# A change to a kernel

A Trainium2 kernel in Tile. Each change is traced through the code before it is run; then its result is given, and at the end why.

## The inputs

From the reference program:

~~~python
D_MODEL = 1024
BATCH = 1
SEQ = 256
DEPTH = 1
CTX_LEN = 256
GRID_W = 64
D_MIX = 1024
HEAD_DIM = 64
N_Q_HEADS = 8
N_KV_HEADS = 2
Q_PER_KV = N_Q_HEADS // N_KV_HEADS
D_ATTN = N_Q_HEADS * HEAD_DIM
D_KV = N_KV_HEADS * HEAD_DIM
N_GM_GROUPS = 8
GM_GROUP_DIM = 64
D_GM = N_GM_GROUPS * GM_GROUP_DIM
CHUNK = 128
Q_BLOCK = 128
D_IN = D_ATTN + 2 * D_KV + 2 * D_GM
ROPE_THETA = 10000.0
N_EXPERTS = 16
CAPACITY_FACTOR = 2
EXPERT_FF = 2048
EPS = 1e-6
DEPTH_2 = 2
MIX_W = 512
N_BRANCH = 4
SWA_HEADS = 8
SWA_KV_HEADS = 2
SWA_WINDOW = 128
CONV_K = 3
NSA_HEADS = 8
NSA_KV_HEADS = 2
CMP_BLOCK = 32
CMP_STRIDE = 16
CMP_HIDDEN = 256
SEL_BLOCK = 64
SEL_TOPK = 16
NSA_WINDOW = 512
RET_HEADS = 4
RET_QK_DIM = 64
RET_V_DIM = 128
RET_CHUNK = 128
ROPE_BASE = 10000.0
D_FF = 2816
SWA_Q = SWA_HEADS * HEAD_DIM
SWA_KV = SWA_KV_HEADS * HEAD_DIM
NSA_Q = NSA_HEADS * HEAD_DIM
NSA_KV = NSA_KV_HEADS * HEAD_DIM
RET_QK = RET_HEADS * RET_QK_DIM
RET_V = RET_HEADS * RET_V_DIM
def setup_inputs(seed=0):
    out = dict(first_inputs(seed))
    for name, value in second_inputs(seed + 1).items():
        if name != "x":
            out[name + "_2"] = value
    return out
def setup_inputs(seed=0):
    import zlib
    import numpy as np
    out = dict(_drawn_inputs(seed))
    spreads = {}
    factors = {'q_gain': 8.0,
     'k_gain': 8.0,
     'ffn1_norm_2': 3.608,
     'merge_gate_bias_2': 8.0,
     'swa_q_gain_2': 23.153,
     'swa_k_gain_2': 80.776,
     'swa_sinks_2': 200.0,
     'nsa_q_gain_2': 67.173,
     'nsa_k_gain_2': 65.395,
     'cmp_pos_k_2': 24.534,
     'cmp_pos_v_2': 40.875,
     'ret_norm_gain_2': 23.028,
     'ffn2_norm_2': 5.539}
    for name, (base, spread) in spreads.items():
        noise = np.random.default_rng([zlib.crc32(name.encode()), seed]).standard_normal(out[name].shape)
        drawn = base * np.exp(spread * noise) if base else spread * noise
        out[name] = __import__('jax').numpy.asarray(drawn.astype(out[name].dtype))
    for name, factor in factors.items():
        out[name] = (out[name] * factor).astype(out[name].dtype)
    return out
~~~

## The kernel

This version passes the check below. Parts that the changes do not touch are left out, as marked.

~~~python
from collections import deque
from contextlib import ExitStack, contextmanager
import numpy as np
import concourse.bacc as bacc
import concourse.bass as bass
import concourse.tile as tile
from concourse import mybir
from concourse.bass_utils import run_bass_kernel_spmd
from collections import deque
F32 = mybir.dt.float32
F32R = mybir.dt.float32r
BF16 = mybir.dt.bfloat16
# ... lines 13 to 17 left out
EPS = 1e-6
NEG = -1e30
class Event:
    def __init__(self):
        self.t = None
class Sched:
    def __init__(self):
        self.now = 0.0
        self.tasks = []
        self.n = 0
    def spawn(self, gen, prio=0):
        done = Event()
        self.n += 1
        self.tasks.append([prio, self.n, self.now, None, gen, done])
        self.tasks.sort(key=lambda t: t[:2])
        return done
    def fire(self, ev, delay=0.0):
        ev.t = self.now + delay
# ... lines 36 to 41 left out
    def run(self):
        while self.tasks:
            best, soon = None, None
            for t in self.tasks:
                r = self._ready(t)
                if r is None:
                    continue
                if r <= self.now:
                    best = t
                    break
                soon = r if soon is None else min(soon, r)
            if best is None:
                assert soon is not None, "strands wait for each other"
                self.now = soon
                continue
            try:
                y = next(best[4])
            except StopIteration:
                self.tasks.remove(best)
                self.fire(best[5])
                continue
            if isinstance(y, Event):
                best[3], best[2] = y, self.now
            else:
                best[3], best[2] = None, self.now + y
class Core:
    def __init__(self, ctx, tc, A):
        self.tc, self.nc, self.A = tc, tc.nc, A
        self.S = Sched()
# ... lines 71 to 73 left out
        self.raw = P("raw", 4)
# ... lines 75 to 82 left out
    def psum(self, **kw):
        self.n_psum += 1
        with ExitStack() as c:
            for n, b in kw.items():
                setattr(self, n, c.enter_context(self.tc.tile_pool(name=f"{n}{self.n_psum}", bufs=b, space=PSUM,
                                                                             reuse_waits="tile")))
            yield
    n_psum = 0
    def bank(self, pool=None):
        return (pool or self.acc).tile([128, 512], F32, name="bank")
    def mm(self, out, lhsT, rhs, start, stop, **kw):
        n = rhs.free_size()
        m = lhsT.free_size()
        d = rhs.dtype
        if d == F32:
            c = max(4 * n, 2 * m) / 2.4
        elif d == F32R:
            c = max(n, 2 * m) / 2.4
        else:
            c = max(n, m) / 2.4
        self.S.now += c
        return self.nc.tensor.matmul(out, lhsT, rhs, start=start, stop=stop, **kw)
# ... lines 105 to 109 left out
    def tp(self, out, x):
        k = x.shape[0]
        self.S.now += 60
        self.nc.tensor.transpose(out, x, self.ident[0:k, 0:k])
    def split(self, full, hi, lo):
        self.nc.scalar.copy(hi, full)
        self.nc.vector.tensor_tensor(lo, full, hi.bitcast(F32), ALU.subtract)
    def rsqrt(self, E, out, v):
        p, n = out.shape
        t = self.sm.tile([128, 16], F32, name="rs_t")[0:p, 0:n]
        u = self.sm.tile([128, 16], F32, name="rs_u")[0:p, 0:n]
        def square():
            if n == 1 and E is self.nc.vector:
                E.scalar_tensor_tensor(t, out, v, out, ALU.mult, ALU.mult)
            else:
                E.tensor_tensor(t, out, out, ALU.mult)
                E.tensor_tensor(t, t, v, ALU.mult)
        E.tensor_scalar(out.bitcast(I32), v.bitcast(I32), -0.5, float(0x5F1FFFF9), ALU.mult, ALU.add)
        square()
        E.tensor_scalar(t, t, -0.703952253, 0.703952253 * 2.38924456, ALU.mult, ALU.add)
        E.tensor_tensor(out, out, t, ALU.mult)
        square()
        E.tensor_scalar(u, t, 0.375, -1.25, ALU.mult, ALU.add)
        E.tensor_tensor(u, u, t, ALU.mult)
        E.tensor_scalar(u, u, 1.875, None, ALU.add)
        E.tensor_tensor(out, out, u, ALU.mult)
class Stream:
    RAW, LAG = 4, 1
    def __init__(self, C):
        self.C = C
        self.raws, self.pieces = [], []
        self.n_dma = self.n_split = self.n_rel = 0
        self.pos = 0
        self.last_piece = {}
        self.tiles, self.rawt, self.slot = {}, {}, {}
# ... lines 145 to 150 stand in the diff
    def piece(self, r, idx):
        self.pieces.append((r, idx))
        self.last_piece[r] = len(self.pieces) - 1
# ... lines 154 to 158 left out
    def retire(self, pool):
        self.retired.add(pool)
# ... lines 161 to 167 stand in the diff
            t = C.raw.tile([128, 2048], F32, name="raw", tag="raw")
            o, vs = 0, []
            for i, src in enumerate(self.raws[self.n_dma]):
                n = int(np.prod(src.shape[1:]))
                v = t[:, o:o + n].rearrange("p (a b) -> p a b", a=src.shape[1])
                if src.shape[0] == 64:
                    nc.sync.dma_start(v[64 * i:64 * i + 64], src)
                else:
                    nc.sync.dma_start(v, src)
                    o += n
                vs.append(v)
            self.rawt[self.n_dma] = vs
            self.n_dma += 1
    def pump(self, limit=2, lag=None):
        C, nc = self.C, self.C.nc
        self.load()
        lag = self.LAG if lag is None else lag
# ... lines 185 to 191 stand in the diff
                if len(self.slots) <= lag:
                    return
                limit -= 1
                pool = self.slots.popleft()
                self.slot[self.n_split] = pool
                s = self.rawt[r][0][idx]
                n = int(np.prod(s.shape[1:]))
# ... lines 199 to 213 stand in the diff
        for _ in range(n):
            pool = self.slot.pop(self.n_rel, None)
            if pool is not None and pool not in self.retired:
                self.slots.append(pool)
            self.n_rel += 1
        if not self.hold:
            self.pump()
class Ring:
    def __init__(self, C, pool, n):
        self.C, self.pool, self.n = C, pool, n
        self.src, self.tiles = [], {}
        self.n_dma = self.n_rel = self.pos = 0
    def add(self, *src):
        self.src.append(src)
# ... lines 228 to 230 left out
    def pump(self):
        C, nc = self.C, self.C.nc
        S = 4 + self.n
        while self.n_dma < len(self.src) and self.n_dma < self.n_rel + S:
# ... lines 235 to 249 left out
    def take(self, n=1):
        p = self.pos
        self.pos += n
        assert self.n_dma >= self.pos
        return [self.tiles.pop(i) for i in range(p, p + n)]
    def free(self, n=1):
        self.n_rel += n
        self.pump()
def consts1():
# ... lines 259 to 281 left out
    k["k_slot"] = np.broadcast_to(np.arange(32, dtype=f), (128, 32)).copy()
    return k
class Stage1:
    NE = 16
    def __init__(self, C, ctx, x):
        self.C = C
# ... lines 288 to 296 left out
        for i, n in enumerate(("c", "c_ctx", "g_mix", "g_ffn")):
# ... lines 298 to 312 left out
        ld(self.gains[:, 0], A["q_gain"].to_broadcast([128, 64]))
        ld(self.gains[:, 1], A["k_gain"].to_broadcast([128, 64]))
# ... lines 315 to 317 left out
        ld(self.vgain, A["v_gain"].to_broadcast([128, 512]))
# ... lines 319 to 326 left out
        self.slot = u.tile([128, 32], F32, name="slot")
# ... lines 328 to 334 left out
        A, R = self.C.A, self.ring
# ... lines 336 to 365 left out
        C, nc = self.C, self.C.nc
        V = nc.vector
# ... lines 368 to 380 left out
        C, nc, R = self.C, self.C.nc, self.ring
        ps = C.bank()
# ... lines 383 to 391 left out
        M = self.u.tile([128, 512], F32, name="qn", bufs=3)
# ... lines 393 to 395 left out
        C, nc = self.C, self.C.nc
# ... lines 397 to 401 left out
        V = self.C.nc.vector
# ... lines 403 to 410 left out
        C = self.C
        ps = C.tr.tile([128, 512], F32, name="tr")
# ... lines 413 to 421 left out
    def head_post(self, ps, n, b, gain, rope, dst):
        C, nc = self.C, self.C.nc
        V = nc.vector
        w = n * 64
        sq = self.t.tile([128, 512], F32, name="sq", bufs=1)
        nc.scalar.activation(sq[:, 0:w], ps, AF.Square)
        v = C.sm.tile([128, 8], F32, name="hv")[:, 0:n]
# ... lines 429 to 433 left out
        qn = self.u.tile([128, 512], F32, name="qn", bufs=3)
# ... lines 435 to 442 left out
            out = self.u.tile([128, 512], F32, name="qn", bufs=3)
# ... lines 444 to 446 left out
            t = self.t.tile([128, 512], F32, name="sq", bufs=1)[:, 0:n * 32].rearrange("p (h d) -> p h d", d=32)
# ... lines 448 to 460 left out
    def attn_job(self, b, i):
        C, nc = self.C, self.C.nc
        V = nc.vector
        sc = [C.bank(C.big) for g in range(2)]
# ... lines 465 to 468 left out
        ps = []
# ... lines 470 to 499 left out
    def main(self, x, first_ev, stream):
        C, nc, S, R = self.C, self.C.nc, self.C.S, self.ring
        V = nc.vector
# ... lines 503 to 538 left out
        for v in range(2):
            sc = s1.tile([128, 8], F32, name=f"sc{v}")
# ... lines 541 to 547 left out
        self.v = u1.tile([128, 512], F32, name="v1", bufs=1).rearrange("p (k d) -> p k d", k=4)
# ... lines 549 to 652 left out
        ps = [[C.bank(C.big) for n in range(2)] for b in range(2)]
        Y = [self.Ya, Yg]
# ... lines 655 to 673 left out
        def second(b):
# ... lines 675 to 681 left out
            for n in range(2):
                xn.append(t.tile([128, 512], F32, name=("pT", "p")[b], bufs=2 + b))
# ... lines 684 to 714 left out
        affT = u1.tile([128, 512], F32, name="v1", bufs=1)[0:16, 0:256]
# ... lines 716 to 741 left out
        pos = s1.tile([128, 2, 16], F32, name="pos")
# ... lines 743 to 762 left out
        for e in range(self.NE):
# ... lines 764 to 779 left out
            GT = t.tile([128, 512], F32, name="sq", bufs=1)[:, 0:256]
# ... lines 781 to 789 left out
            Y = C.tr.tile([128, 512], F32, name="tr")
# ... lines 791 to 852 left out
class Stage2:
    TAIL = 5
    def __init__(self, C, ctx):
        self.C = C
        nc, A = C.nc, C.A
        cst = ctx.enter_context(C.tc.tile_pool(name="cst2", bufs=1))
# ... lines 859 to 862 left out
        self.nsink = cst.tile([128, 2, 8], F32, name="nsink")
# ... lines 864 to 868 left out
        C, nc, A = self.C, self.C.nc, self.C.A
# ... lines 870 to 899 left out
        W.add_slots(ctx.enter_context(self.C.tc.tile_pool(name="whl", bufs=6, side="right", reuse_waits="tile")), 6)
    def begin(self, ctx, W):
        C, nc, A = self.C, self.C.nc, self.C.A
# ... lines 903 to 905 left out
        C.htp, C.wk = P("htp", 1), P("wk", 2)
# ... lines 907 to 909 left out
        C = self.C
# ... lines 911 to 916 left out
        C = self.C
# ... lines 918 to 923 left out
        self.C = C
# ... lines 925 to 1013 left out
        C = self.C
        return (C.htp.tile([128, 8, 256], F32R, name="hh"), C.htp.tile([128, 8, 256], F32R, name="hl"))
    def norm_blk(self, x, b, gain, h, stats=None):
        C, nc = self.C, self.C.nc
        V = nc.vector
# ... lines 1019 to 1052 left out
    def ffn(self, x, h, ev, after, retire=False):
        C, nc, W, S = self.C, self.C.nc, self.W, self.C.S
        V = nc.vector
# ... lines 1056 to 1082 left out
        done = []
        for b in range(2):
            yield ev[b]
            o = slice(b * 128, b * 128 + 128)
            for c in range(2):
                ps = C.bank()
# ... lines 1089 to 1096 left out
                done.append(S.spawn(first(ps, b, c), 0))
        for f in range(4, 22):
            ps = C.bank()
# ... lines 1100 to 1109 left out
            if f == 4:
                for e in done:
# ... lines 1112 to 1134 left out
    def nmm(self, h, w, ps, b, width, ks):
        C = self.C
        o = slice(b * 128, b * 128 + 128)
        for i, k in enumerate(ks):
            C.mm3(ps, (h[0][:, k, o], h[1][:, k, o]), [t[:, i] for t in w], k == 0, k == 7)
    KS = {256: [(0, 1, 2, 3), (4, 5, 6, 7)], 280: [(0, 1, 2), (3, 4, 5), (6, 7)]}
    def nchunk(self, h, width, post):
        C, W = self.C, self.W
        pss = [C.bank() for b in range(2)]
# ... lines 1144 to 1155 left out
    def tchunk(self, h, post):
        C, W = self.C, self.W
        ps = C.bank().rearrange("p (a b) -> p a b", a=2)
        for j in range(2):
            (w,) = W.take(1)
            for k in range(8):
                C.mm3(ps[:, j], [t[:, k] for t in w], (h[0][:, k], h[1][:, k]), k == 0, k == 7)
                if k % 4 == 3:
# ... lines 1164 to 1188 stand in the diff
        nc.scalar.copy(qT[:, :, b * 128:b * 128 + 128], t.rearrange("p (i t) -> p i t", i=4))
        yield 1000
# ... lines 1191 to 1200 stand in the diff
        yield 500
    def softmax(self, ss, p, nsink=None, factor=None, clamp=False):
        C, nc = self.C, self.C.nc
        V = nc.vector
# ... lines 1205 to 1210 stand in the diff
        if nsink is not None:
# ... lines 1212 to 1227 stand in the diff
        rd = C.sm.tile([128, 8], F32, name="rd")[:, 0:2 * R]
        V.reciprocal(rd, den)
        if factor is not None:
            rd3 = rd.rearrange("p (g r) -> p g r", g=2)
            V.tensor_tensor(rd3, rd3, factor, ALU.mult)
        for g in range(2):
            for r in range(R):
                c = slice(g * R + r, g * R + r + 1)
                V.tensor_scalar(p[:, g, r], p[:, g, r], rd[:, c], None, ALU.mult)
    def transp(self, p, n, t):
        C, nc = self.C, self.C.nc
        ps = C.tr.tile([128, 512], F32, name="tr")
        for i in range(n):
            C.tp(ps[:, i * 128:i * 128 + 128], p[:, i * 128:i * 128 + 128])
        nc.scalar.copy(t.rearrange("p a b -> p (a b)"), ps[:, 0:n * 128])
# ... lines 1243 to 1261 stand in the diff
        t = self.C.wk.tile([128, 4, 128], F32, name="pT")
        self.transp(p, n, t[:, 0:n])
        return t
    def swa_items(self, l, qT, kT, v, Y):
        C, items = self.C, []
        ns = self.nsink[:, l].rearrange("p (g i) -> p g i", g=2)
        M0, M1 = self.mask[:, 0:128], self.mask[:, 128:256]
        def item(b, ii):
# ... lines 1270 to 1300 stand in the diff
        for i in range(4):
            items.append(item(1, (i,)))
        return items
    def cmp_items(self, qT, kcT, gt, pcT):
# ... lines 1305 to 1322 stand in the diff
        M0 = self.mask[:, 0:128]
        outs = {}
        def item(b, i, ww):
            L = 128 * (b + 1)
# ... lines 1327 to 1348 stand in the diff
                        for g in range(2):
                            C.mm(o[64 * g:64 * g + 64, 0:128], v[:, kb, w, 64 * g:64 * g + 64],
                                 pT[:, (g * R + r) * (b + 1) + kb], w + kb == 0, False)
                C.S.now -= 213 * R * (b + 1)
                if ww[-1] == 1:
                    ro = slice(32 * i, 32 * i + 32)
# ... lines 1355 to 1361 stand in the diff
        for i in range(4):
            for w in range(2):
                items.append(item(1, i, (w,)))
        return items
    def compress(self, l, kk, kcT, vc):
        C, nc, A = self.C, self.C.nc, self.C.A
        V = nc.vector
        cols = self.cols[l]
        for i, n in enumerate(("cmp_wk2_2", "cmp_wv2_2")):
            nc.gpsimd.dma_start(self.cw2[:, i], A[n][l].rearrange("(c p) d -> p c d", p=128))
        w2 = self.cw2
        yield self.ev_kk
        for kv in range(2):
            for g in range(2):
                src = kk[:, 2 * kv + g].rearrange("p (n s) -> p n s", s=16)
                for half in range(2):
                    V.tensor_tensor(
                        self.cmpB[:, kv, 8 * half:8 * half + 8, 16 * g:16 * g + 15].rearrange("p a n -> p n a"),
                        src[:, half:half + 15, 0:16:2],
                        cols[:, 72 + 16 * kv + 8 * half:80 + 16 * kv + 8 * half][:, None, :].to_broadcast([128, 15, 8]),
                        ALU.add)
        C.S.fire(self.ev_B, 3000)
        yield self.ev_hid
        ps = self.hid_ps
        x = C.wk.tile([128, 256], F32, name="gate")[0:64]
# ... lines 1387 to 1397 stand in the diff
        hT = C.wk.tile([128, 2, 2, 32], F32, name="chT", bufs=1)
        nc.scalar.activation(hT.rearrange("p c k n -> p (c k n)"), tp[:, 0:128], AF.Copy, scale=0.5)
# ... lines 1400 to 1426 stand in the diff
        V.tensor_scalar(kcT, tp[:, 0:32], cols[:, 147:148], None, ALU.mult)
        yield 500
    def compress_mm(self):
        C, W = self.C, self.W
        yield self.ev_B
        self.hid_ps = C.bank()
# ... lines 1433 to 1440 left out
        C.S.fire(self.ev_hid)
    def ret_rot(self, ps, b, which, qkT):
        C, nc = self.C, self.C.nc
        V = nc.vector
        rs = []
        cos = self.rot[:, b, 0][:, None, :].to_broadcast([128, 8, 32])
        sin = self.rot[:, b, 1][:, None, :].to_broadcast([128, 8, 32])
        src = ps.rearrange("p (h e d) -> p h e d", e=2, d=32)
        rr = C.wk.tile([128, 8, 2, 32], F32, name="qn")
        t1 = C.wk.tile([128, 512], F32, name="sq")[:, 0:256].rearrange("p (h d) -> p h d", d=32)
        V.tensor_tensor(rr[:, :, 0], src[:, :, 0], cos, ALU.mult)
        V.tensor_tensor(t1, src[:, :, 1], sin, ALU.mult)
        V.tensor_tensor(rr[:, :, 0], rr[:, :, 0], t1, ALU.subtract)
        V.tensor_tensor(rr[:, :, 1], src[:, :, 0], sin, ALU.mult)
        t2 = C.wk.tile([128, 512], F32, name="sq")[:, 0:256].rearrange("p (h d) -> p h d", d=32)
# ... lines 1456 to 1462 left out
        nc.scalar.copy(qkT[:, :, b * 128:b * 128 + 128], tp.rearrange("p (w t) -> p w t", w=4))
        yield 1000
    def ret_job(self, l, qkT, v, sg, Y, evs):
        C, nc = self.C, self.C.nc
        V = nc.vector
# ... lines 1468 to 1470 left out
        att = []
# ... lines 1472 to 1478 stand in the diff
            V.tensor_tensor(a[:, 0:256], ps[:, 0:256], self.dec[:, h], ALU.mult)
            V.tensor_tensor(a[:, 256:384], ps[:, 256:384], self.dec[:, h, 0:128], ALU.mult)
            att.append(a)
            yield 1000
# ... lines 1483 to 1489 stand in the diff
                    C.mm(ps[:, h], att[h][:, 0:128], v[:, 0, e], True, True)
# ... lines 1491 to 1496 stand in the diff
                V.bn_stats(st[:, h], ps[:, h])
            for h in range(4):
                V.bn_aggr(mv[:, h], st[:, h])
            ve = C.sm.tile([128, 4], F32, name="bve")
# ... lines 1501 to 1519 stand in the diff
        a = self.ysp.tile([128, 4, 256], F32R, name="yh")
        b = self.ysp.tile([128, 4, 256], F32R, name="yl")
        return a, b
    def m4(self, dtype=F32):
        return self.mx.tile([128, 4, 256], dtype, name="m4", bufs=4)
    def mix(self, x, l, h, ev, after):
        C, nc, A, S, W = self.C, self.C.nc, self.C.A, self.C.S, self.W
        V = nc.vector
        cols = self.cols[l]
        mx = self.mx
        self.ev_kk, self.ev_B, self.ev_hid = Event(), Event(), Event()
        self.pc = [mx.tile([128, 2, 4, 32], F32, name=f"pc{b}") for b in range(2)]
        for b in range(2):
            nc.gpsimd.memset(self.pc[b][:, :, :, 16:32], 0.0)
        self.chv = mx.tile([128, 2, 4, 32], F32, name="chv")
        nc.gpsimd.memset(self.chv[:, :, :, 16:32], 0.0)
        self.cw2 = mx.tile([128, 2, 2, 64], F32, name="cw2")
        qTa, qTc, kk = self.m4(), self.m4(), self.m4()
        nc.gpsimd.memset(kk[64:128, :, 255:256], 0.0)
        kT = mx.tile([128, 2, 256], F32, name="nkT")
        v = mx.tile([128, 2, 2, 128], F32, name="nv")
        gt = mx.tile([128, 2, 8, 3], F32, name="gt")
        kcT = mx.tile([128, 32], F32, name="kcT")
        vc = mx.tile([128, 2, 64], F32, name="vc")
        pcT = [mx.tile([128, 2, 128], F32, name=f"pcT{b}") for b in range(2)]
        kTa = mx.tile([128, 256], F32, name="akT")
        va = mx.tile([128, 2, 128], F32, name="av")
        cdone = S.spawn(self.compress(l, kk, kcT, vc), 1)
        evs = []
        post = lambda gen: evs.append(S.spawn(gen, 0))
        def strand(waits, gen):
            def g():
                for e in waits:
                    yield e
                yield from gen()
            return S.spawn(g(), 2)
        def post_ak(ps, b):
            nc.scalar.copy(va[:, b], ps[:, 128:256])
# ... lines 1558 to 1560 left out
        for b in range(2):
            yield ev[b]
            ps = [C.bank() for _ in range(2)]
# ... lines 1564 to 1574 left out
        swa = strand(list(evs), lambda: self.pipe(self.swa_items(l, qTa, kTa, va, Ya)))
        evs = []
        post = lambda gen: evs.append(S.spawn(gen, 0))
        def kc_post(ps, b):
            n = C.wk.tile([128, 4, 2, 64], F32, name="qn")
            nc.scalar.copy(n, ps[:, 0:256].rearrange("p (a d) -> p a d", d=64)[:, :, None, :].to_broadcast([128, 4, 2, 64]))
# ... lines 1581 to 1586 left out
            if b == 0:
                nc.scalar.copy(kk[64:128, :, 0:127], t4[64:128, :, 1:128])
            else:
                nc.scalar.copy(kk[64:128, :, 127:255], t4[64:128])
                S.fire(self.ev_kk, 500)
            yield 1000
        def post_ks(ps, b):
            nc.scalar.copy(v[:, b, 0], ps[:, 128:256])
            post(self.k_post(ps[:, 0:128], b, kT[:, 0], cols[:, 148:149]))
        def post_kw(ps, b):
            nc.scalar.copy(v[:, b, 1], ps[:, 128:256])
            g = gt[:, b].rearrange("p a b -> p (a b)")
# ... lines 1599 to 1601 left out
        yield from self.nchunk(h, 256, lambda ps, b: post(kc_post(ps, b)))
        yield from self.nchunk(h, 512, lambda ps, b: post(self.q_post(ps, b, qTc)))
        yield from self.compress_mm()
        yield from self.nchunk(h, 256, post_ks)
        yield from self.nchunk(h, 280, post_kw)
        Yc = self.new_Y()
        nsa = strand(list(evs) + [cdone, swa], lambda: self.pipe(
            self.cmp_items(qTc, kcT, gt, pcT) + self.nsa_items(qTc, kT, v, gt, vc, pcT, Yc)))
        rqk = self.m4()
        evs = []
        yield from self.nchunk(h, 512, lambda ps, b: evs.append(S.spawn(self.ret_rot(ps, b, None, rqk), 0)))
        yield swa
        rv = self.m4().rearrange("p a b -> p (a b)").rearrange("p (a b) -> p a b", a=2)
        yield from self.nchunk(h, 512, lambda ps, b: nc.scalar.copy(rv[:, b], ps))
        macc = self.ysp.tile([128, 8, 256], F32, name="macc", bufs=1)
        yield from self.branch(h, 0, Ya, macc, cols, True)
        yield nsa
        sg = self.m4()
        for i in range(2):
            def post_dg(ps):
                t = C.wk.tile([128, 512], F32, name="sq")
# ... lines 1623 to 1626 left out
            yield from self.tchunk(h, post_dg)
        Yd = self.new_Y()
        ret = S.spawn(self.ret_job(l, rqk, rv, sg, Yd, list(evs)), 2)
        yield from self.branch(h, 2, Yc, macc, cols, False)
        yield ret
        Yb = self.new_Y()
        for i in range(2):
# ... lines 1634 to 1637 left out
            yield from self.tchunk(h, lambda ps: nc.scalar.copy(bx[:, :, 0:256], ps))
            yield from self.tchunk(h, lambda ps: V.tensor_tensor(z[:, :, 2:258], ps, bx[:, :, 0:256], ALU.mult))
# ... lines 1640 to 1648 left out
            yield from self.tchunk(h, post_bb)
        yield from self.branch(h, 3, Yd, macc, cols, False)
        yield from self.branch(h, 1, Yb, macc, cols, False, True)
        self.more.close()
# ... lines 1653 to 1659 stand in the diff
                C.mm3(ps[b][n], X, [t[:, 0, n * 512:n * 512 + 512] for t in w], k == 0, k == 7)
        K0 = 3
# ... lines 1662 to 1678 left out
    def branch(self, h, n, Y, macc, cols, first, last=False):
        C, nc, W = self.C, self.C.nc, self.W
        V = nc.vector
        if last:
            self.mhl = []
        for d2 in range(4):
            (wb,) = W.take(1)
            for j in range(2):
                dt = 2 * d2 + j
                (wg,) = W.take(1)
                ps = C.bank().rearrange("p (a b) -> p a b", a=2)
# ... lines 1690 to 1693 left out
                for k in range(4):
                    C.mm3(ps[:, 1], [t[:, k, j * 128:j * 128 + 128] for t in wb], (Y[0][:, k], Y[1][:, k]),
# ... lines 1696 to 1706 left out
                if last:
                    if dt % 4 == 0:
                        self.mhl.append((self.m4(F32R), self.m4(F32R)))
                    mh, ml = [t[:, dt % 4] for t in self.mhl[-1]]
                    nc.scalar.activation(mh, a, AF.Copy, scale=0.5)
                    V.scalar_tensor_tensor(ml, a, 0.5, mh.bitcast(F32), ALU.mult, ALU.subtract)
    def main(self, x, first_ev):
        C, S = self.C, self.C.S
        def norm_strand(b, gain, h, e, stats):
            def g():
                yield from self.norm_blk(x, b, gain, h, stats)
                S.fire(e[b])
            return g()
        def norms(gain):
            h, e = [], [Event(), Event()]
            def after(b, stats=None):
                if not h:
                    h.extend(self.new_h())
                S.spawn(norm_strand(b, gain, h, e, stats), 0)
            return after, h, e
        after, h, e = norms(self.cols[0][:, 0:8])
# ... lines 1728 to 1741 left out
        for l in range(2):
            c = self.cols[l]
# ... lines 1744 to 1750 stand in the diff
                if l == 0:
                    after, h2, e2 = norms(self.cols[1][:, 0:8])
                else:
                    after, h2, e2 = self.final, None, None
                yield from self.ffn(x, h, e, after)
            h, e = h2, e2
        self.more.close()
def two_blocks(ctx, tc, A, out):
    nc = tc.nc
    C = Core(ctx, tc, A)
    x = C.xp.tile([128, 2, 1024], F32, name="x")
    ev = [Event(), Event()]
# ... lines 1763 to 1766 left out
    with ExitStack() as c0:
        S2 = Stage2(C, c0)
        S2.final = final
        with ExitStack() as c1:
            S1 = Stage1(C, c1, x)
            def after_early():
                S2.open_pieces(c0, stream)
                C.S.spawn(S2.columns(S1.s1), 0)
# ... lines 1775 to 1778 left out
            with C.psum(acc=2, big=4):
                C.S.spawn(S1.main(x, ev, stream), 9)
                C.S.run()
        with ExitStack() as c2:
            S2.begin(c2, stream)
            C.S.spawn(S2.main(x, ev), 9)
# ... lines 1785 to 1787 left out
_INS = ['x', 'c', 'ctx', 'c_ctx', 'w_mod', 'b_mod', 'g_mix', 'g_ffn', 'w_in', 'q_gain', 'k_gain', 'v_gain', 'w_s',
        'b_s', 'w_out', 'w_router', 'w1', 'w3', 'w2', 'g_final', 'ffn1_norm_2', 'ffn1_w_gate_2', 'ffn1_w_up_2',
# ... lines 1790 to 1793 left out
def kernel(**inputs):
# ... lines 1795 to 1798 left out
    for name, a in feed.items():
# ... lines 1800 to 1807 left out
~~~

## The check

Each version is built for the chip and then run in the instruction-level simulator with its race detector on. The run must end, and the outputs must be finite and agree with the reference within bounds. A version can fail by a data race, a semaphore race, a deadlock, NaN or inf, wrong values, a read of memory that it has not written, or a refusal by the build. The simulator fills memory that was never written with NaN and refuses most reads of bytes that still belong to an earlier tile. Tile gives a tile its slot at its first write; tiles of one tag take their slots in the order in which the code first writes them, while other ready work may be reordered; a deadlock over slots is found when the kernel is built. The race detector takes semaphore waits and drains, with what follows from them, as order. Queue order serves between TensorE's matmuls and transposes, except in the row-tile case below; on another engine it does not order a compute instruction's write after an earlier compute instruction's read, whatever the distance. It also counts as data races, when nothing orders them, two engines on one PSUM bank and 32-partition quadrant, reads included; two matmuls from different row tiles of one tiling mode into one bank and quadrant; and two Pool instructions in which different Q7 cores both read or both write the same 16 partitions, the cores being counted from each operand's start partition. A wait on an engine's compute instruction covers its earlier compute instructions. Most reads of SBUF or PSUM bytes last written under another tensor's name are refused, padding included.

## Change 1, to the kernel above

~~~diff
--- before.py
+++ after.py
@@ -145,6 +145,7 @@
         self.slots = deque()
         self.retired = set()
         self.hold = False
+        self.late = deque()
     def raw(self, *src):
         self.raws.append(src)
         return len(self.raws) - 1
@@ -161,7 +162,7 @@
         self.slots = deque(p for p in self.slots if p is not pool)
     def _gone(self, r):
         p = self.last_piece[r]
-        return p < (self.n_rel if self.pieces[p][1] is None else self.n_split)
+        return p < (self.n_rel if self.pieces[p][1] is None else self.n_split - len(self.late))
     def load(self):
         C, nc = self.C, self.C.nc
         while self.n_dma < len(self.raws) and (self.n_dma < self.RAW or self._gone(self.n_dma - self.RAW)):
@@ -185,7 +186,11 @@
         while limit and self.n_split < len(self.pieces):
             r, idx = self.pieces[self.n_split]
             if r >= self.n_dma:
-                return
+                if not self.late:
+                    return
+                self.finish(0)
+                self.load()
+                continue
             if idx is None:
                 self.tiles[self.n_split] = self.rawt[r]
             else:
@@ -199,15 +204,21 @@
                 h, l = [pool.tile([128, 1024], F32R, name=x, tag=x)[:, 0:n].rearrange("p (a b) -> p a b", a=s.shape[1])
                         for x in ("wh", "wl")]
                 nc.scalar.copy(h, s)
-                nc.vector.tensor_tensor(l, s, h.bitcast(F32), ALU.subtract)
                 self.tiles[self.n_split] = (h, l)
+                self.finish(0)
+                self.late.append((h, l, s))
             self.n_split += 1
             self.load()
+    def finish(self, n):
+        while len(self.late) > n:
+            h, l, s = self.late.popleft()
+            self.C.nc.vector.tensor_tensor(l, s, h.bitcast(F32), ALU.subtract)
     def take(self, n):
         p = self.pos
         self.pos += n
         if self.n_split < self.pos:
             self.pump(self.pos - self.n_split, 0)
+        self.finish(min(len(self.late), self.n_split - self.pos))
         assert self.n_split >= self.pos, ("ring of pieces too short", self.n_split, self.pos, self.n_dma, len(self.slots), self.n_rel)
         return [self.tiles.pop(i) for i in range(p, p + n)]
     def free(self, n):
@@ -1164,25 +1175,28 @@
                     yield 0
             W.free(1)
         post(ps)
-    def head_rstd(self, ps, n):
+    def head_rstd(self, x, n):
         C, nc = self.C, self.C.nc
         E = nc.gpsimd
         sq = C.wk.tile([128, 512], F32, name="sq")[:, 0:n * 64]
-        nc.scalar.activation(sq, ps, AF.Square)
+        nc.scalar.activation(sq, x, AF.Square)
+        yield 900
         v = C.sm.tile([128, 8], F32, name="hv")[:, 0:n]
         nc.vector.tensor_reduce(v, sq.rearrange("p (h d) -> p h d", d=64), AX.X, ALU.add)
         E.tensor_scalar(v, v, 1.0 / 64, EPS, ALU.mult, ALU.add)
         r = C.sm.tile([128, 8], F32, name="hr")[:, 0:n]
         C.rsqrt(E, r, v)
+        yield 5000
         return r
     def q_post(self, ps, b, qT):
         C, nc = self.C, self.C.nc
         qn = C.wk.tile([128, 4, 2, 64], F32, name="qn")
-        r = self.head_rstd(ps, 8)
-        for g in range(2):
-            nc.vector.tensor_tensor(qn[:, :, g], ps[:, g * 256:g * 256 + 256].rearrange("p (i d) -> p i d", d=64),
-                                    r[:, g * 4:g * 4 + 4][:, :, None].to_broadcast([128, 4, 64]), ALU.mult)
-        yield 8000
+        x = qn.rearrange("p i g d -> p (i g d)")
+        nc.scalar.copy(qn.rearrange("p i g d -> p g i d"), ps.rearrange("p (g i d) -> p g i d", g=2, d=64))
+        r = yield from self.head_rstd(x, 8)
+        x = x.rearrange("p (h d) -> p h d", d=64)
+        nc.vector.tensor_tensor(x, x, r[:, :, None].to_broadcast([128, 8, 64]), ALU.mult)
+        yield 2000
         t = C.tr.tile([128, 512], F32, name="tr")
         for i in range(4):
             C.tp(t[:, i * 128:i * 128 + 128], qn[:, i].rearrange("p g d -> p (g d)"))
@@ -1191,10 +1205,10 @@
     def k_post(self, ps, b, kT, gain):
         C, nc = self.C, self.C.nc
         kn = C.wk.tile([128, 2, 64], F32, name="kn")
-        r = self.head_rstd(ps, 2)
-        nc.vector.tensor_tensor(kn, ps.rearrange("p (h d) -> p h d", d=64),
-                                r[:, :, None].to_broadcast([128, 2, 64]), ALU.mult)
-        yield 7000
+        nc.scalar.copy(kn.rearrange("p g d -> p (g d)"), ps)
+        r = yield from self.head_rstd(kn.rearrange("p g d -> p (g d)"), 2)
+        nc.vector.tensor_tensor(kn, kn, r[:, :, None].to_broadcast([128, 2, 64]), ALU.mult)
+        yield 1500
         t = C.tr.tile([128, 512], F32, name="tr")
         C.tp(t[:, 0:128], kn.rearrange("p g d -> p (g d)"))
         nc.vector.tensor_scalar(kT[:, b * 128:b * 128 + 128], t[:, 0:128], gain, None, ALU.mult)
@@ -1205,6 +1219,7 @@
         R = ss[0].shape[1]
         nm = C.sm.tile([128, 8], F32, name="nm")[:, 0:2 * R]
         den = C.sm.tile([128, 8], F32, name="den")[:, 0:2 * R]
+        yield 500
         for g in range(2):
             V.tensor_reduce(nm[:, g * R:g * R + R], ss[g], AX.X, ALU.max, negate=True)
         nm3 = nm.rearrange("p (g r) -> p g r", g=2)
@@ -1212,16 +1227,19 @@
             V.tensor_tensor(nm3, nm3, nsink, ALU.min)
         if clamp:
             V.tensor_scalar(nm, nm, 1e28, None, ALU.min)
+        yield 800
         for g in range(2):
             for r in range(R):
                 c = slice(g * R + r, g * R + r + 1)
                 nc.scalar.activation(p[:, g, r], ss[g][:, r], AF.Exp, bias=nm[:, c], accum_out=den[:, c])
+        yield 1200
         den3 = den.rearrange("p (g r) -> p g r", g=2)
         if nsink is not None:
             e = C.sm.tile([128, 8], F32, name="es")[:, 0:2 * R]
             e3 = e.rearrange("p (g r) -> p g r", g=2)
             V.tensor_tensor(e3, nm3, nsink, ALU.subtract)
             nc.scalar.activation(e, e, AF.Exp)
+            yield 500
             V.tensor_tensor(den, den, e, ALU.add)
         if clamp:
             V.tensor_scalar(den, den, 1e-30, None, ALU.max)
@@ -1243,19 +1261,27 @@
     def y_out(self, o, Y, t, b):
         nc = self.C.nc
         s = slice(b * 128, b * 128 + 128)
+        yield 600
         nc.scalar.copy(Y[0][:, t, s], o[:, 0:128])
+        yield 600
         nc.vector.tensor_tensor(Y[1][:, t, s], o[:, 0:128], Y[0][:, t, s].bitcast(F32), ALU.subtract)
     TICK = 3600
     def pipe(self, items):
-        st, n = {}, len(items)
-        for j in range(n + 3):
-            if 0 <= j - 3 < n:
-                items[j - 3][2](st.pop(j - 3))
-            if 0 <= j - 2 < n:
-                st[j - 2] = items[j - 2][1](st[j - 2])
-            if j < n:
-                st[j] = items[j][0]()
+        S = self.C.S
+        def strand(scores, turn, values):
+            p = yield from scores()
+            yield 1500
+            t = turn(p)
+            yield 1500
+            yield from values(t)
+        done = []
+        for j, it in enumerate(items):
+            if j > 1:
+                yield done[j - 2]
+            done.append(S.spawn(strand(*it), 2))
             yield self.TICK
+        for e in done:
+            yield e
     def new_p(self):
         return self.C.wk.tile([128, 512], F32, name="p", bufs=3)
     def turn(self, p, n):
@@ -1270,31 +1296,30 @@
             L = 128 * (b + 1)
             R = len(ii)
             def scores():
-                sc = [C.bank() for g in range(2)]
+                sc = [C.bank(C.att) for g in range(2)]
                 for j, i in enumerate(ii):
                     for g in range(2):
                         ro = slice(64 * g, 64 * g + 64)
                         o = sc[g][:, j * L:j * L + L]
                         C.mm(o, qT[ro, i, b * 128:b * 128 + 128], kT[ro, 0:L], True, False)
-                    C.S.now -= 4 * L / 2.4
                     for g in range(2):
                         o = sc[g][:, j * L:j * L + L]
                         if b:
                             C.mm(o[:, 0:128], C.identb, M1, False, False)
                         C.mm(o[:, L - 128:L], C.identb, M0, False, True)
                 p = self.new_p()
-                self.softmax([t[:, 0:R * L].rearrange("p (r k) -> p r k", r=R) for t in sc],
-                             p.rearrange("p (g r k) -> p g r k", g=2, r=R), nsink=ns[:, :, ii[0]:ii[0] + R])
+                yield from self.softmax([t[:, 0:R * L].rearrange("p (r k) -> p r k", r=R) for t in sc],
+                                        p.rearrange("p (g r k) -> p g r k", g=2, r=R), nsink=ns[:, :, ii[0]:ii[0] + R])
                 return p
             def values(pT):
                 for j, i in enumerate(ii):
-                    o = C.bank()
+                    o = C.bank(C.att)
                     for kb in range(b + 1):
                         for g in range(2):
                             C.mm(o[64 * g:64 * g + 64, 0:128], v[:, kb, 64 * g:64 * g + 64],
                                  pT[:, (g * R + j) * (b + 1) + kb], kb == 0, kb == b)
                     C.S.now -= 213 * (b + 1)
-                    self.y_out(o, Y, i, b)
+                    yield from self.y_out(o, Y, i, b)
             return scores, lambda p: self.turn(p, 4), values
         for ii in ((0, 1), (2, 3)):
             items.append(item(0, ii))
@@ -1305,18 +1330,18 @@
         C, items = self.C, []
         def item(b):
             def scores():
-                sc = [C.bank() for g in range(2)]
+                sc = [C.bank(C.att) for g in range(2)]
                 for i in range(4):
                     for g in range(2):
                         ro = slice(64 * g, 64 * g + 64)
                         o = sc[g][:, 16 * i:16 * i + 16]
                         C.mm(o, qT[ro, i, b * 128:b * 128 + 128], kcT[ro, 16 * g:16 * g + 16], True, False)
                         C.mm(o, C.identb, self.mask[:, 256 + 16 * b:272 + 16 * b], False, True)
-                self.softmax([t[:, 0:64].rearrange("p (r k) -> p r k", r=4) for t in sc], self.pc[b][:, :, :, 0:16],
-                             factor=gt[:, b].rearrange("p (g i) c -> p g i c", g=2)[:, :, :, 0], clamp=True)
+                yield from self.softmax([t[:, 0:64].rearrange("p (r k) -> p r k", r=4) for t in sc], self.pc[b][:, :, :, 0:16],
+                                        factor=gt[:, b].rearrange("p (g i) c -> p g i c", g=2)[:, :, :, 0], clamp=True)
             def turn(_):
                 self.transp(self.pc[b].rearrange("p a b c -> p (a b c)"), 2, pcT[b])
-            return scores, turn, lambda _: None
+            return scores, turn, lambda _: iter(())
         return [item(b) for b in range(2)]
     def nsa_items(self, qT, kT, v, gt, vc, pcT, Y):
         C, items = self.C, []
@@ -1327,22 +1352,21 @@
             R = len(ww)
             w0 = ww[0]
             def scores():
-                sc = [C.bank() for g in range(2)]
+                sc = [C.bank(C.att) for g in range(2)]
                 s = [t[:, 0:R * L].rearrange("p (r k) -> p r k", r=R) for t in sc]
                 for g in range(2):
                     ro = slice(64 * g, 64 * g + 64)
                     C.mm(s[g], qT[ro, i, b * 128:b * 128 + 128], kT[ro, w0:w0 + R, 0:L], True, False)
-                C.S.now -= 4 * R * L / 2.4
                 for g in range(2):
                     for r in range(R):
                         C.mm(s[g][:, r, L - 128:L], C.identb, M0, False, r == R - 1)
                 p = self.new_p()
                 f = gt[:, b].rearrange("p (g i) c -> p g i c", g=2)[:, :, i, 1 + w0:1 + w0 + R]
-                self.softmax(s, p.rearrange("p (g r k) -> p g r k", g=2, r=R), factor=f)
+                yield from self.softmax(s, p.rearrange("p (g r k) -> p g r k", g=2, r=R), factor=f)
                 return p
             def values(pT):
                 if w0 == 0:
-                    outs[b, i] = C.bank()
+                    outs[b, i] = C.bank(C.att)
                 o = outs[b, i]
                 for r, w in enumerate(ww):
                     for kb in range(b + 1):
@@ -1355,7 +1379,8 @@
                     for g in range(2):
                         C.mm(o[64 * g:64 * g + 64, 0:128], vc[ro, g], pcT[b][ro, g], False, True,
                              tile_position=(32 * i, 64 * g))
-                    self.y_out(outs.pop((b, i)), Y, i, b)
+                    yield from self.y_out(outs.pop((b, i)), Y, i, b)
+                yield 0
             return scores, lambda p: self.turn(p, 4), values
         for i in range(4):
             items.append(item(0, i, (0, 1)))
@@ -1387,11 +1412,14 @@
         nc.scalar.copy(x, ps[0:64, 0:256])
         t = C.wk.tile([128, 256], F32, name="gate")[0:64]
         nc.scalar.activation(t, x, AF.Square)
+        yield 1200
         V.tensor_scalar(t, t, 0.044715, 1.0, ALU.mult, ALU.add)
         V.tensor_tensor(t, t, x, ALU.mult)
+        yield 1000
         nc.scalar.activation(t, t, AF.Tanh, scale=float(np.sqrt(2.0 / np.pi)))
+        yield 1000
         V.scalar_tensor_tensor(t, t, 1.0, x, ALU.add, ALU.mult)
-        yield 4500
+        yield 1500
         tp = C.tr.tile([128, 512], F32, name="tr")
         for c in range(2):
             C.tp(tp[:, c * 64:c * 64 + 64], t[:, c * 128:c * 128 + 128])
@@ -1400,27 +1428,32 @@
         hv = self.chv
         rep = lambda g: V.tensor_copy(hv[:, :, :, 0:16], hT[:, :, 1, 16 * g:16 * g + 16][:, :, None, :].to_broadcast(
             [128, 2, 4, 16]))
+        yield 1000
         rep(0)
         yield 1500
-        ps = C.bank()
+        ps = C.bank(C.att)
         for c in range(2):
             C.mm(ps[0:32, 0:64], hT[:, c, 0], w2[:, 0, c], c == 0, c == 1)
         kn = C.wk.tile([32, 2, 64], F32, name="kcn", bufs=1)
+        for d in range(2):
+            nc.scalar.copy(kn[:, d], ps[0:32, 0:64])
+        ps = C.bank(C.att)
+        for g in range(2):
+            if g:
+                rep(1)
+                yield 1500
+            for c in range(2):
+                C.mm(ps[:, 64 * g:64 * g + 64], hv[:, c].rearrange("p a b -> p (a b)"), w2[:, 1, c], c == 0, c == 1)
+        nc.scalar.copy(vc.rearrange("p g d -> p (g d)"), ps[:, 0:128])
         sq = C.wk.tile([32, 64], F32, name="kcsq", bufs=1)
         v1 = C.sm.tile([32, 1], F32, name="kcv")
-        nc.scalar.activation(sq, ps[0:32, 0:64], AF.Square, accum_out=v1)
-        V.tensor_scalar(v1, v1, 1.0 / 64, EPS, ALU.mult, ALU.add)
+        nc.scalar.activation(sq, kn[:, 0], AF.Square, accum_out=v1)
+        yield 1000
+        E = nc.gpsimd
+        E.tensor_scalar(v1, v1, 1.0 / 64, EPS, ALU.mult, ALU.add)
         r = C.sm.tile([32, 1], F32, name="kcr")
-        C.rsqrt(nc.gpsimd, r, v1)
-        for d in range(2):
-            V.tensor_scalar(kn[:, d], ps[0:32, 0:64], r, None, ALU.mult)
-        ps = C.bank()
-        for g in range(2):
-            for c in range(2):
-                C.mm(ps[:, 64 * g:64 * g + 64], hv[:, c].rearrange("p a b -> p (a b)"), w2[:, 1, c], c == 0, c == 1)
-            if g == 0:
-                rep(1)
-        nc.scalar.copy(vc.rearrange("p g d -> p (g d)"), ps[:, 0:128])
+        C.rsqrt(E, r, v1)
+        E.tensor_scalar(kn, kn, r, None, ALU.mult)
         yield 3000
         tp = C.tr.tile([128, 512], F32, name="tr")
         C.tp(tp[:, 0:32], kn.rearrange("p a d -> p (a d)"))
@@ -1472,7 +1505,7 @@
         for h in range(4):
             ro = slice(64 * (h % 2), 64 * (h % 2) + 64)
             kT, qT = qkT[ro, 2 + h // 2], qkT[ro, h // 2]
-            ps = C.bank()
+            ps = C.bank(C.att)
             C.mm(ps[:, 0:256], kT[:, 0:128], qT, True, True)
             C.mm(ps[:, 256:384], kT[:, 128:256], qT[:, 128:256], True, True)
             a = C.wk.tile([128, 2, 258], F32, name="u2", bufs=4).rearrange("p a b -> p (a b)")
@@ -1483,7 +1516,7 @@
         yield 2000
         pss = []
         for b in range(2):
-            ps = C.bank().rearrange("p (a b) -> p a b", a=4)
+            ps = C.bank(C.att).rearrange("p (a b) -> p a b", a=4)
             for h in range(4):
                 e = slice(128 * h, 128 * h + 128)
                 if b == 0:
@@ -1491,6 +1524,7 @@
                 else:
                     C.mm(ps[:, h], att[h][:, 128:256], v[:, 0, e], True, False)
                     C.mm(ps[:, h], att[h][:, 256:384], v[:, 1, e], False, True)
+            yield 1000
             st = C.sm.tile([128, 4, 6], F32, name="bst")
             mv = C.sm.tile([128, 4, 2], F32, name="bmv")
             for h in range(4):
@@ -1501,19 +1535,23 @@
             V.tensor_scalar(ve, mv[:, :, 1], EPS, None, ALU.add)
             r = C.sm.tile([128, 4], F32, name="brs")
             C.rsqrt(nc.gpsimd, r, ve)
+            yield 4500
             on = self.new_p().rearrange("p (h e) -> p h e", h=4)
             for h in range(4):
                 V.tensor_scalar(on[:, h], ps[:, h], mv[:, h, 0:1], r[:, h:h + 1], ALU.subtract, ALU.mult)
-            yield 6000
+            yield 2000
             tp = C.tr.tile([128, 512], F32, name="tr")
             for h in range(4):
                 C.tp(tp[:, h * 128:h * 128 + 128], on[:, h])
+            yield 500
             bs = slice(b * 128, b * 128 + 128)
             yt = C.wk.tile([128, 4, 128], F32, name="pT")
             for h in range(4):
                 V.scalar_tensor_tensor(yt[:, h], tp[:, h * 128:h * 128 + 128], cols[:, 142 + h:143 + h], sg[:, h, bs],
                                        ALU.mult, ALU.mult)
+            yield 1500
             nc.scalar.copy(Y[0][:, :, bs], yt)
+            yield 700
             V.tensor_tensor(Y[1][:, :, bs], yt, Y[0][:, :, bs].bitcast(F32), ALU.subtract)
             yield 0
     def new_Y(self):
@@ -1653,7 +1691,7 @@
         self.open_more()
         yield 1500
         m = self.mhl
-        ps = [[C.bank() for n in range(2)] for b in range(2)]
+        ps = [[C.bank((C.acc, C.att)[n]) for n in range(2)] for b in range(2)]
         def out(k, b, w):
             X = [t[:, k % 4, b * 128:b * 128 + 128] for t in m[k // 4]]
             for n in range(2):
@@ -1744,7 +1782,7 @@
             with pool(f"hidA{l}", 5) as C.hid, C.psum(acc=2, big=4):
                 after, h2, e2 = norms(c[:, 8:16])
                 yield from self.ffn(x, h, e, after, True)
-            with pool(f"mx{l}", 1) as self.mx, C.psum(acc=6):
+            with pool(f"mx{l}", 1) as self.mx, C.psum(acc=2, att=4):
                 after, h, e = norms(c[:, 16:24])
                 yield from self.mix(x, l, h2, e2, after)
             with pool(f"hidB{l}", 5) as C.hid, C.psum(acc=2, big=4):
~~~

### Trace

1. The hunks, in diff order.
 - `Stream.late`: a deque of pending `(h, l, s)` subtractions. `_gone` counts fewer pieces as done. `pump` may flush, `take` flushes, and the `wl` write moves later.
 - `head_rstd` becomes a generator that reads an SBUF copy. `q_post` and `k_post` copy PSUM into `qn`/`kn` first.
 - `softmax` and `y_out` become generators. `pipe` spawns strands.
 - The swa, cmp and nsa items take banks from `C.att`.
 - `compress` is reordered: `kcn` is copied first, and its scaling moves to GpSimd.
 - `ret_job` gains yields and uses `C.att`. The last `ps` of `mix` is split between acc and att, and the pools become `acc=2, att=4`.

2. Bank count. Before, `acc=6`; now 2+4=6, the same as the `acc=2, big=4` of the ffn phases, so PSUM holds it. `psum` does `setattr(self, n, ...)` for each keyword, so `C.att` exists inside `mix`, where every new use runs. The use in `ps = [[C.bank((C.acc, C.att)[n]) ...` is also inside it and takes two of each pool.

3. Can `l` be read unwritten? First piece 0: `copy(h)`, `finish(0)` on an empty deque, append; n_split=1. Piece 1: `finish(0)` writes l of 0 and appends 1; n_split=2. `take(1)`: pos=1, `finish(min(1, 1))` leaves piece 1 pending, and piece 0 is complete. The next take with n_split=2 has pos=2, so `finish(0)` writes l of 1. At the last piece n_split equals pos, so the deque is flushed. With split pieces only, every taken `l` has its subtraction emitted earlier.

4. A mixed ring: a piece with `idx is None` raises n_split without touching `late`. Suppose q is pending and one raw piece follows: n_split=q+2. `take` reaching pos=q+1 then computes min(1, 1)=1 and leaves q unflushed. Is that state reachable at the take? `pump` passes the raw piece and goes on to the next split piece. It either splits that one, where `finish(0)` writes q, or meets `r >= self.n_dma`, where `finish(0)` also writes q, or returns for lack of slots. In the last case later frees of earlier pieces add slots and pump again before q comes up. Only `hold`, set in unprinted lines, could suppress those pumps. The printed path flushes q in time; a small doubt stays.

5. The raw ring: does the delayed read lose its buffer? `_gone` now tests `p < self.n_split - len(self.late)`, so a raw tile whose last subtraction is pending is not replaced. With load blocked that way, pump calls `finish(0)`, `load()` and `continue`s; if load is still blocked on the second pass, `late` is empty and it returns as before. No endless loop, and no `ring of pieces too short` caused by the delay.

6. `q_post` layout. `qn` is [128,4,2,64]; the copy writes `p g i d` from ps as (g i d). The flat x has heads ordered (i g), the reduction gives eight sums in that order, and `r[:, :, None]` multiplies x viewed as (h d), the same order. Transposes take `qn[:, i]` as (g d). Values agree with the former per-g multiply. GpSimd touches only `hv`, `hr` and the rsqrt tiles in SBUF; PSUM is read by ScalarE. The Trainium skill's PSUM page bars GpSimd from PSUM, and that is kept.

7. acc=2. `nchunk` holds two banks. `q_post` and `k_post` now release theirs after the first ScalarE copy, `ret_rot` after its reads before any yield, and `hid_ps` after `nc.scalar.copy(x, ps[0:64, 0:256])`. Could that copy wait for a later acc tile? It needs a `gate` slot only. A qn slot comes free through tr transposes, which need no acc bank. No cycle is found.

8. `pipe` at j=0,1: both spawn. j=2 waits `done[0]`, so at most two items are live. Banks: two sc each gives 4; o of the older item takes a slot of its own sc, already read by its Exp. For b=1, `outs[1, i]` stays over two items: 1 held, then 2+2 sc requested. The later sc pair waits for the older item's Exp, which depends on nothing later. `p` has 3 buffers and `pT` 2, enough for two live items. At the end `for e in done` waits for all, so `yield swa` and `yield nsa` still cover every Y write.

9. Can item (1,i,(1,)) reach `outs[b, i]` before item (1,i,(0,)) makes it? Both strands have prio 2 and the same delays: 500, 800, 1200, 1500, 1500. The second spawns 3600 later with a larger n, and tasks sort by (prio, n), so at each step the first is ready no later and is picked first. Similarly `pcT[0]` is written in item 0, done before item 2 starts; `pcT[1]` in item 1, long before the b=1 items. The dictionary and the data exist in time.

10. Accumulation and row tiles. In sc[g] only row half g and the full `identb` matmuls write; in o the two g halves lie in different quadrants and start at `w + kb == 0`. The 32-row matmuls into one o share one i. New interleaving puts other strands' matmuls in other banks, so no `start` clears a stranger's group.

11. `compress`: `kn[:, d]` is written twice by ScalarE, then Square with `accum_out=v1`; GpSimd computes r and scales kn in place over 32 partitions, all operands starting at partition 0, so the Q7 cores keep their own rows. `rep(1)` rewrites `hv` after the g=0 matmuls were issued; Tile tracks that write after read and orders it. `ps` is reassigned only after both copies from the first bank. `v1` and `r` are fresh tiles written before they are read.

12. `ret_job`: ps of b is held across 1000+4500 while only branch 2 runs, on acc. `tp`, `yt` and `on` are written before each yield and read after. The generators' printed callers all use `yield from`; `kc_post`'s hidden lines are not decided here.

13. Weighing: no printed line gives a certain failure. The riskiest access is the late `wl` write behind a raw piece (step 4), closed by `finish(0)` in `pump` at the next split or at the blocked load. Next is slot cycling under interleaved strands, closed by consistent strand order and early PSUM copies. The forecast is that the version passes.

Verdict before the run: it passes the check (chance of passing: 73 in 100).

### Result

The version passed the check.

## Why change 1 passed

A near version deadlocked:

~~~text
DeadlockException: Deadlock detected!
Tile bank_7342 (needed by I-7435, InstMatmult from kernel.py::104) is waiting for a slot of tag 'bank' (without tag= or offset=, a tile's tag is its name) of pool 'acc3' (bufs=6); all of that tag's slots are held by bank_7198, bank_7341, bank_7392, bank_7393, bank_7409, bank_7424.
Tile raw_7533 (needed by I-7534, InstDMACopy from kernel.py::177) is waiting for a slot of tag 'raw' (without tag= or offset=, a tile's tag is its name) of pool 'raw' (bufs=4); all of that tag's slots are held by raw_7154, raw_7156, raw_7158, raw_7448.
If the tiles on a line above must be live at the same time, raise bufs= for their tag or give some of them another tag.
[cut]
~~~

From that version to this one (the hunks that bear on the fault; one other is left out):

~~~diff
--- before.py
+++ after.py
@@ -1176,9 +1176,9 @@
             W.free(1)
         post(ps)
-    def head_rstd(self, ps, n):
+    def head_rstd(self, x, n):
         C, nc = self.C, self.C.nc
         E = nc.gpsimd
         sq = C.wk.tile([128, 512], F32, name="sq")[:, 0:n * 64]
-        nc.scalar.activation(sq, ps, AF.Square)
+        nc.scalar.activation(sq, x, AF.Square)
         yield 900
         v = C.sm.tile([128, 8], F32, name="hv")[:, 0:n]
@@ -1191,9 +1191,10 @@
     def q_post(self, ps, b, qT):
         C, nc = self.C, self.C.nc
-        r = yield from self.head_rstd(ps, 8)
         qn = C.wk.tile([128, 4, 2, 64], F32, name="qn")
-        for g in range(2):
-            nc.vector.tensor_tensor(qn[:, :, g], ps[:, g * 256:g * 256 + 256].rearrange("p (i d) -> p i d", d=64),
-                                    r[:, g * 4:g * 4 + 4][:, :, None].to_broadcast([128, 4, 64]), ALU.mult)
+        x = qn.rearrange("p i g d -> p (i g d)")
+        nc.scalar.copy(qn.rearrange("p i g d -> p g i d"), ps.rearrange("p (g i d) -> p g i d", g=2, d=64))
+        r = yield from self.head_rstd(x, 8)
+        x = x.rearrange("p (h d) -> p h d", d=64)
+        nc.vector.tensor_tensor(x, x, r[:, :, None].to_broadcast([128, 8, 64]), ALU.mult)
         yield 2000
         t = C.tr.tile([128, 512], F32, name="tr")
@@ -1204,8 +1205,8 @@
     def k_post(self, ps, b, kT, gain):
         C, nc = self.C, self.C.nc
-        r = yield from self.head_rstd(ps, 2)
         kn = C.wk.tile([128, 2, 64], F32, name="kn")
-        nc.vector.tensor_tensor(kn, ps.rearrange("p (h d) -> p h d", d=64),
-                                r[:, :, None].to_broadcast([128, 2, 64]), ALU.mult)
+        nc.scalar.copy(kn.rearrange("p g d -> p (g d)"), ps)
+        r = yield from self.head_rstd(kn.rearrange("p g d -> p (g d)"), 2)
+        nc.vector.tensor_tensor(kn, kn, r[:, :, None].to_broadcast([128, 2, 64]), ALU.mult)
         yield 1500
         t = C.tr.tile([128, 512], F32, name="tr")
@@ -1268,10 +1269,8 @@
     def pipe(self, items):
         S = self.C.S
-        turned = [Event() for _ in items]
-        def strand(j, scores, turn, values):
+        def strand(scores, turn, values):
             p = yield from scores()
             yield 1500
             t = turn(p)
-            S.fire(turned[j])
             yield 1500
             yield from values(t)
@@ -1279,6 +1278,6 @@
         for j, it in enumerate(items):
             if j > 1:
-                yield turned[j - 2]
-            done.append(S.spawn(strand(j, *it), 2))
+                yield done[j - 2]
+            done.append(S.spawn(strand(*it), 2))
             yield self.TICK
         for e in done:
@@ -1298,5 +1297,5 @@
             R = len(ii)
             def scores():
-                sc = [C.bank() for g in range(2)]
+                sc = [C.bank(C.att) for g in range(2)]
                 for j, i in enumerate(ii):
                     for g in range(2):
@@ -1316,5 +1314,5 @@
             def values(pT):
                 for j, i in enumerate(ii):
-                    o = C.bank()
+                    o = C.bank(C.att)
                     for kb in range(b + 1):
                         for g in range(2):
@@ -1333,5 +1331,5 @@
         def item(b):
             def scores():
-                sc = [C.bank() for g in range(2)]
+                sc = [C.bank(C.att) for g in range(2)]
                 for i in range(4):
                     for g in range(2):
@@ -1355,10 +1353,9 @@
             w0 = ww[0]
             def scores():
-                sc = [C.bank() for g in range(2)]
+                sc = [C.bank(C.att) for g in range(2)]
                 s = [t[:, 0:R * L].rearrange("p (r k) -> p r k", r=R) for t in sc]
                 for g in range(2):
                     ro = slice(64 * g, 64 * g + 64)
                     C.mm(s[g], qT[ro, i, b * 128:b * 128 + 128], kT[ro, w0:w0 + R, 0:L], True, False)
-                C.S.now -= 4 * R * L / 2.4
                 for g in range(2):
                     for r in range(R):
@@ -1370,5 +1367,5 @@
             def values(pT):
                 if w0 == 0:
-                    outs[b, i] = C.bank()
+                    outs[b, i] = C.bank(C.att)
                 o = outs[b, i]
                 for r, w in enumerate(ww):
@@ -1435,5 +1432,5 @@
         rep(0)
         yield 1500
-        ps = C.bank()
+        ps = C.bank(C.att)
         for c in range(2):
             C.mm(ps[0:32, 0:64], hT[:, c, 0], w2[:, 0, c], c == 0, c == 1)
@@ -1441,5 +1438,5 @@
         for d in range(2):
             nc.scalar.copy(kn[:, d], ps[0:32, 0:64])
-        ps = C.bank()
+        ps = C.bank(C.att)
         for g in range(2):
             if g:
@@ -1509,5 +1506,5 @@
             ro = slice(64 * (h % 2), 64 * (h % 2) + 64)
             kT, qT = qkT[ro, 2 + h // 2], qkT[ro, h // 2]
-            ps = C.bank()
+            ps = C.bank(C.att)
             C.mm(ps[:, 0:256], kT[:, 0:128], qT, True, True)
             C.mm(ps[:, 256:384], kT[:, 128:256], qT[:, 128:256], True, True)
@@ -1520,5 +1517,5 @@
         pss = []
         for b in range(2):
-            ps = C.bank().rearrange("p (a b) -> p a b", a=4)
+            ps = C.bank(C.att).rearrange("p (a b) -> p a b", a=4)
             for h in range(4):
                 e = slice(128 * h, 128 * h + 128)
@@ -1695,5 +1692,5 @@
         yield 1500
         m = self.mhl
-        ps = [[C.bank() for n in range(2)] for b in range(2)]
+        ps = [[C.bank((C.acc, C.att)[n]) for n in range(2)] for b in range(2)]
         def out(k, b, w):
             X = [t[:, k % 4, b * 128:b * 128 + 128] for t in m[k // 4]]
@@ -1786,5 +1783,5 @@
                 after, h2, e2 = norms(c[:, 8:16])
                 yield from self.ffn(x, h, e, after, True)
-            with pool(f"mx{l}", 1) as self.mx, C.psum(acc=6):
+            with pool(f"mx{l}", 1) as self.mx, C.psum(acc=2, att=4):
                 after, h, e = norms(c[:, 16:24])
                 yield from self.mix(x, l, h2, e2, after)
~~~

The tightest place is PSUM bank reuse inside `mix`, once the strands yield in mid-use. Two things hold it. Attention, `compress` and `ret_job` take banks from `C.att` under `C.psum(acc=2, att=4)`, so a bank drawn there cannot occupy a slot that `nchunk`, `tchunk` or `branch` needs; `hid_ps`, which `compress` reads, still comes from acc. In `q_post` and `k_post` the copy `nc.scalar.copy(..., ps...)` is now the post's only read of the bank, and it is issued before `head_rstd` yields.

The near version lacked both. It had one pool, `acc=6`, its posts read `ps` again after `yield from self.head_rstd`, and `pipe` went on after `turned[j - 2]`, before the older item's values were finished. Its message names pool `acc3` (bufs=6): bank_7342, needed by the matmul I-7435, waits while six banks hold every slot. bank_7341 among the holders is likely its pair. raw_7533 waits too, likely because the weight stream stalls behind the matmuls.

The rule, from the check's text: tiles of one tag get slots in the order in which the code first writes them. When all of the tag's slots are held and the last read of every holder can run only after the waiting write, a cycle closes. Which strands own the six banks is not printed. `yield done[j - 2]` also limits `pipe` to two live items.

On a chip. No chip run of this version is shown, and a pass in the simulator leaves that open.

The trace in hindsight. Steps 7 and 8 decided it: early release of acc banks, and two live items over four att banks (one held `outs` bank plus 2+2 makes five, so the later pair waits on the older item's Exp). The run contradicts no step, but step 5 is too broad: with a raw piece passed behind the pending piece q, `self.n_split - len(self.late)` is q+1, so `_gone` can count q's raw tile as gone while its subtraction is still pending. Step 13 ranked the late `wl` write above slot cycling, though the near run broke on slots. Step 2 treated `acc=2, att=4` as a count and never asked why the pools are split. Step 8 also left out that `compress` draws on att while swa may run. Step 4's raw-piece doubt rested on left-out `hold` lines, and step 7 on left-out lines of `ret_rot`; step 12 left `kc_post` open. The pass settles all three for this build.

To carry over. When straight-line code is split into interleaved strands, list for each PSUM tag which banks stay held across a yield, and check that their last reads do not sit behind a first write waiting for the same tag.
